# A change to a kernel

A Trainium2 kernel in Tile for eight cores. Each change is traced through the code before it is run; then its result is given, and at the end why.

## The inputs

From the reference program:

~~~python
D_MODEL = 1024
BATCH = 1
SEQ = 512
DEPTH = 2
SB_HEADS = 4
SB_HEAD_DIM = 64
Q_BLOCK = 128
RET_HEADS = 4
RET_QK_DIM = 64
RET_V_DIM = 128
RET_CHUNK = 128
ROPE_BASE = 10000.0
POOL_GROUPS = 4
POOL_GROUP_DIM = 64
POOL_WINDOWS = (2, 4, 8, 16)
N_BRANCHES = 3
D_FF = 2816
EPS = 1e-6
SB_W = SB_HEADS * SB_HEAD_DIM
RET_QK_W = RET_HEADS * RET_QK_DIM
RET_V_W = RET_HEADS * RET_V_DIM
POOL_W = POOL_GROUPS * POOL_GROUP_DIM
SPLITS = (SB_W, SB_W, SB_W, RET_QK_W, RET_QK_W, RET_V_W, RET_V_W, POOL_W, N_BRANCHES * D_MODEL)
D_IN = SB_W * 3 + RET_QK_W * 2 + RET_V_W * 2 + POOL_W + N_BRANCHES * D_MODEL
kernel_name = "hybrid_sb_retention_pool_macaron"
_drawn_inputs = setup_float32
def setup_float32(seed: int = 0) -> dict:
    key = jax.random.key(0)
    ks = jax.random.split(key, 20)
    def w(k, shape, fan_in):
        return jax.random.normal(k, shape, jnp.float32) * (fan_in ** -0.5)
    def gain(k, shape):
        return 1.0 + 0.02 * jax.random.normal(k, shape, jnp.float32)
    return {
        "x": jax.random.normal(ks[0], (BATCH, SEQ, D_MODEL), jnp.float32),
        "g_ffn1": gain(ks[1], (DEPTH, D_MODEL)),
        "w1_ffn1": w(ks[2], (DEPTH, D_MODEL, D_FF), D_MODEL),
        "w3_ffn1": w(ks[3], (DEPTH, D_MODEL, D_FF), D_MODEL),
        "w2_ffn1": w(ks[4], (DEPTH, D_FF, D_MODEL), D_FF),
        "g_mix": gain(ks[5], (DEPTH, D_MODEL)),
        "w_in": w(ks[6], (DEPTH, D_MODEL, D_IN), D_MODEL),
        "w_branch_sb": w(ks[7], (DEPTH, SB_W, D_MODEL), SB_W),
        "w_branch_ret": w(ks[8], (DEPTH, RET_V_W, D_MODEL), RET_V_W),
        "w_branch_pool": w(ks[9], (DEPTH, POOL_W, D_MODEL), POOL_W),
        "w_pool": w(ks[10], (DEPTH, POOL_GROUPS, POOL_GROUP_DIM, POOL_GROUP_DIM), POOL_GROUP_DIM),
        "pool_scale": gain(ks[11], (DEPTH, POOL_W)),
        "w_out": w(ks[12], (DEPTH, D_MODEL, D_MODEL), D_MODEL),
        "g_ffn2": gain(ks[13], (DEPTH, D_MODEL)),
        "w1_ffn2": w(ks[14], (DEPTH, D_MODEL, D_FF), D_MODEL),
        "w3_ffn2": w(ks[15], (DEPTH, D_MODEL, D_FF), D_MODEL),
        "w2_ffn2": w(ks[16], (DEPTH, D_FF, D_MODEL), D_FF),
        "g_final": gain(ks[17], (D_MODEL,)),
    }
def setup_float32(seed=0):
    import zlib
    import numpy as np
    out = dict(_drawn_inputs(seed))
    spreads = {}
    factors = {'g_ffn1': 4.123, 'pool_scale': 20.561, 'g_ffn2': 30.424, 'g_final': 23.808, 'g_mix': 3.659}
    for name, (base, spread) in spreads.items():
        noise = np.random.default_rng([zlib.crc32(name.encode()), seed]).standard_normal(out[name].shape)
        drawn = base * np.exp(spread * noise) if base else spread * noise
        out[name] = __import__('jax').numpy.asarray(drawn.astype(out[name].dtype))
    for name, factor in factors.items():
        out[name] = (out[name] * factor).astype(out[name].dtype)
    return out
def setup_inputs():
    return {k: jnp.asarray(v).astype(jnp.bfloat16) for k, v in setup_float32(0).items()}
~~~

## The kernel

This version passes the check below. Lines that stand in the diff are not repeated here, as marked.

~~~python
import numpy as np
import ml_dtypes
import concourse.bass as bass
from concourse import mybir
BF = mybir.dt.bfloat16
F32 = mybir.dt.float32
AF = mybir.ActivationFunctionType
OP = mybir.AluOpType
GROUPS = [list(range(8))]
MESH = ("core_a", "core_b", "hbm")
D = 1024
S = 512
L = 2
NC = 2
CH = S // NC
OT = CH // 8
NB = CH // 128
FF = 352
FT = [(0, 128), (128, 128), (256, 96)]
EPS = 1e-6
def input_shard_spec():
    return {
        "w1_ffn1": (None, None, MESH), "w3_ffn1": (None, None, MESH), "w2_ffn1": (None, MESH, None),
        "w1_ffn2": (None, None, MESH), "w3_ffn2": (None, None, MESH), "w2_ffn2": (None, MESH, None),
        "w_branch_sb": (None, None, MESH), "w_branch_ret": (None, None, MESH), "w_branch_pool": (None, None, MESH),
        "w_out": (None, MESH, None),
    }
def tables():
    half = 32
    inv = 10000.0 ** (-np.arange(half) / half)
    pos = np.arange(S)
    ang = pos[:, None] * inv[None, :]
    cos = np.concatenate([np.cos(ang), np.cos(ang)], 1).T
    sin = np.concatenate([np.sin(ang), np.sin(ang)], 1).T
    kt = np.zeros((4, 128, 2, S), np.float32)
    qt = np.zeros((8, 128, 2, NC, 128), np.float32)
    for h in range(4):
        lg = np.log(1.0 - 2.0 ** (-5.0 - h))
        dec = np.exp(pos * lg)
        kt[h, :64, 0] = 1.0
        kt[h, 64:, 0] = cos / dec / 8.0
        kt[h, 64:, 1] = sin / dec / 8.0
        for p in range(2):
            for c in range(NC):
                t = c * CH + p * 128 + np.arange(128)
                qt[2 * h + p, :64, 0, c] = 0.125
                qt[2 * h + p, 64:, 0, c] = cos[:, t] * dec[t]
                qt[2 * h + p, 64:, 1, c] = sin[:, t] * dec[t]
    msk = np.zeros((2, 128, 4, 128), np.float32)
    pool = np.zeros((8, 128, 5, 128), np.float32)
    kk, qq = np.arange(128)[:, None], np.arange(128)[None, :]
    for p in range(2):
        for j in range(2):
            dq = p * 128 + qq - (j * 128 + kk)
            msk[p, :, j] = np.where(dq > 0, 0.0, -1e30)
            msk[p, :, 2 + j] = np.where(dq >= 0, 1.0, 0.0)
        for g, win in enumerate((2, 4, 8, 16)):
            for i, (c, blk) in enumerate([(0, 0), (0, 1), (1, 1), (1, 2), (1, 3)]):
                t = c * CH + p * 128 + qq
                s = blk * 128 + kk
                cnt = np.minimum(t + 1, win)
                pool[2 * g + p, :, i] = np.where((s <= t) & (s > t - win), 1.0 / cnt, 0.0) - (s == t)
    swap = np.zeros((128, 128), np.float32)
    for i in range(32):
        swap[96 + i, 64 + i] = -1.0
        swap[64 + i, 96 + i] = 1.0
# ... lines 67 to 113 stand in the diff
        nc.vector.memset(nones[:], -1.0)
        epsb = wp.tile([128, 2], F32, name="epsb")
        nc.vector.memset(epsb[:, 0:1], EPS)
# ... lines 117 to 122 stand in the diff
                e = out
                while len(e.shape) > 2:
                    e = e[:, 0]
                nc.vector.memset(e[0:1, 0:1], 0.0)
            dma(out=out, in_=in_)
        paced = [False]
        def ffn_tiles(l, f):
            W[l][f"f{f}"] = (wp.tile([128, 8, FF], BF, name=f"w1_{l}{f}"), wp.tile([128, 8, FF], BF, name=f"w3_{l}{f}"),
                             wp.tile([128, 3, D], BF, name=f"w2_{l}{f}"))
        def load_ffn(l, f):
            w1, w3, w2 = W[l][f"f{f}"]
            for k0 in (0, 4):
                for t, n in ((w1, "w1"), (w3, "w3")):
                    src = ins[f"{n}_ffn{f}"][l].rearrange("(k p) n -> p k n", p=128)
                    yield 1.2, adma(out=t[:, k0:k0 + 4, :], in_=src[:, k0:k0 + 4, :])
            src = ins[f"w2_ffn{f}"][l]
            for k in range(2):
                yield 0.73, adma(out=w2[:, k, :], in_=src[k * 128:(k + 1) * 128, :])
            yield 0.73, adma(out=w2[0:96, 2, :], in_=src[256:352, :])
        def mix_tiles(l):
            t = (wp.tile([128, 8, 128], BF, name=f"wk{l}"), wp.tile([128, 8, 256], BF, name=f"wv{l}"),
                 wp.tile([128, 8, 256], BF, name=f"wq{l}"), wp.tile([128, 3, 8, 128], BF, name=f"wg{l}"),
                 wp.tile([128, 12, 128], BF, name=f"wb{l}"), wp.tile([128, D], BF, name=f"wo{l}"),
                 wp.tile([128, 128], BF, name=f"wpl{l}"), wp.tile([128, 1], F32, name=f"psc{l}"))
            wb, wpl = t[4], t[6]
            nc.gpsimd.memset(wb[64:128, 0:4, :], 0.0)
            nc.gpsimd.memset(wb[0:64, 8:12, :], 0.0)
            nc.gpsimd.memset(wpl[:], 0.0)
            W[l]["mix"] = t
        def load_mix(l):
            wk, wv, wq, wg, wb, wo, wpl, psc = W[l]["mix"]
            w = ins["w_in"][l].rearrange("(k p) n -> p k n", p=128)
            yield 0.73, adma(out=wk[:, :, 0:64], in_=w[:, :, bass.ds(256 + hh * 64, 64)])
            yield 0.73, adma(out=wk[:, :, 64:128], in_=w[:, :, bass.ds(1024 + hh * 64, 64)])
            yield 0.73, adma(out=wq[:, :, 0:64], in_=w[:, :, bass.ds(hh * 64, 64)])
            yield 0.73, adma(out=wq[:, :, 64:128], in_=w[:, :, bass.ds(768 + hh * 64, 64)])
            yield 1.46, adma(out=wq[:, :, 128:256], in_=w[:, :, bass.ds(1792 + hh * 128, 128)])
            yield 0.73, adma(out=wv[:, :, 0:64], in_=w[:, :, bass.ds(512 + hh * 64, 64)])
            yield 0.73, adma(out=wv[:, :, 64:128], in_=w[:, :, bass.ds(2304 + hh * 64, 64)])
            yield 1.46, adma(out=wv[:, :, 128:256], in_=w[:, :, bass.ds(1280 + hh * 128, 128)])
            if l == 0:
                yield 0.73, adma(out=ktab[:].rearrange("p a b -> p (a b)"), in_=kt_d[bass.ds(hh, 1)].rearrange("o p f -> (o p) f"))
                yield 0.5, adma(out=qtab[:].rearrange("p a b c -> p (a b c)"), in_=qt_d[bass.ds(pid, 1)].rearrange("o p f -> (o p) f"))
                yield 0.9, adma(out=mp[:].rearrange("p a b -> p (a b)"), in_=mp_d[bass.ds(pid, 1)].rearrange("o p f -> (o p) f"))
            yield 0.1, adma(out=wpl[64:128, 64:128], in_=ins["w_pool"][l, bass.ds(hh, 1)].rearrange("o c e -> (o c) e"))
            pscb = wp.tile([128, 1], BF, name=f"pscb{l}")
            yield 0.1, adma(out=pscb[64:128, :], in_=ins["pool_scale"][l, bass.ds(hh * 64, 64)].rearrange("(p o) -> p o", o=1))
            nc.gpsimd.tensor_copy(psc[64:128, :], pscb[64:128, :])
            for b in range(3):
                yield 1.46, adma(out=wg[:, b], in_=w[:, :, bass.ds(2560 + b * D + pid * 128, 128)])
            yield 0.4, adma(out=wb[0:64, 0:4, :], in_=ins["w_branch_sb"][l].rearrange("(h p) n -> p h n", p=64))
            yield 0.73, adma(out=wb[:, 4:8, :], in_=ins["w_branch_ret"][l].rearrange("(h p) n -> p h n", p=128))
            yield 0.4, adma(out=wb[64:128, 8:12, :], in_=ins["w_branch_pool"][l].rearrange("(h p) n -> p h n", p=64))
# ... lines 176 to 182 stand in the diff
            ffn_tiles(l, 2)
        ktab = wp.tile([128, 2, S], F32, name="ktab")
# ... lines 185 to 205 stand in the diff
            s = next(sems)
            inc = cc.remote_dma_broadcast_einops(dst, src, remote_sem=s, **kw)
            cc.wait_inc(s, inc, acquire=[dst])
        clock = [0.0]
        def mm(o, lhs, rhs, start, stop):
            n = 1
            for d in rhs.shape[1:]:
                n *= d
            clock[0] += max(0.03, n / 1950.0 + 0.003)
# ... lines 215 to 235 stand in the diff
                yield 0.1, LIGHT
        def norm_send(c, gi):
            x = xT[c]
            sq = sp.tile([128, 8, OT], BF, name=f"sq{c}", bufs=1)
            nc.scalar.activation(sq[:], x[:], AF.Square)
# ... lines 241 to 247 stand in the diff
            nc.scalar.activation(lg[:], ss[:, 0:OT], AF.Ln, scale=1.0 / D, bias=eps1)
            rs = sp.tile([128, OT], F32, name="rs")
            nc.scalar.activation(rs[:], lg[:], AF.Exp, scale=-0.5)
            hs = sp.tile([128, 8, OT], BF, name=f"hs{c}", bufs=1)
# ... lines 252 to 266 stand in the diff
                    mm(rv[:, k, b * 16:b * 16 + 16], rcv[c][b][:, k * 128:(k + 1) * 128], sel, True, True)
            nc.vector.tensor_tensor(xT[c][:], xT[c][:], rv, OP.add)
            yield from norm_send(c, gi)
        def sigmoid(e, src):
            nc.scalar.activation(e, src, AF.Exp, scale=-1.0)
            nc.scalar.activation(e, e, AF.Ln, bias=one1[:e.shape[0]])
            nc.scalar.activation(e, e, AF.Exp, scale=-1.0)
        def send_partial(c, b, lhs, w, ks):
            snd = sp.tile([128, D], BF, name="snd", bufs=2)
            yps = [ps.tile([128, 512], F32, name="yp", tag="mm", bufs=4) for n in range(2)]
            for part in ((range(ks - 1), [ks - 1]) if ks > 1 else ([0],)):
                for n in range(2):
                    for i in part:
                        mm(yps[n][:], lhs[i], w[i][:, n * 512:(n + 1) * 512], i == 0, i == ks - 1)
            nc.scalar.activation(snd[:, 0:512], yps[0][:], AF.Copy)
            nc.vector.tensor_copy(snd[:, 512:1024], yps[1][:])
            bcast(rcv[c][b][:], snd[:], rearrange="R (S t) f -> S (R t) f", sizes={"t": 16})
        def own_order(t):
            return t.rearrange("p (r b t) -> p r b t", b=NB, t=16)
# ... lines 286 to 294 stand in the diff
            for j, (o, m) in enumerate(FT):
                ab = ps.tile([128, 2, CH], F32, name="ab", tag="mm", bufs=4)
                a = sp.tile([128, CH], F32, name=f"a{c}")
# ... lines 298 to 318 stand in the diff
            hc = sp.tile([128, 8, NB, 128], BF, name="hc", bufs=1)
            for b in range(NB):
                nc.vector.tensor_copy(hc[:, :, b, :].rearrange("p k (r t) -> p r k t", t=OT), h[:, 4 * b:4 * b + 4, :, :])
            kp = ps.tile([128, 2, CH], F32, name="kp", tag="mm", bufs=4)
            for k in range(8):
                mm(kp[:, 0, :].rearrange("p (r t) -> p r t", t=OT), wk[:, k, :], h[:, :, k, :], k == 0, k == 7)
            kraw = sp.tile([128, CH], BF, name="kraw", bufs=1)
            nc.scalar.activation(kraw[:], kp[:, 0, :], AF.Copy)
            myh = sp.tile([128, 8, 128], BF, name="myh", bufs=1)
            nc.vector.tensor_copy(myh[:], hc[:, :, bass.ds(parv, 1), :].rearrange("p k o t -> p k (o t)"))
            qg = ps.tile([128, 4, 128], F32, name="qg", tag="mm", bufs=4)
# ... lines 330 to 372 stand in the diff
            nc.scalar.activation(ev, ev, AF.Exp, scale=-1.0)
# ... lines 374 to 429 stand in the diff
                for k in range(8):
                    mm(g[:, 0, :].rearrange("p (r t) -> p r t", t=OT), wg[:, b, k, :], hT[c][:, :, k, :], k == 0, k == 7)
                gc = sp.tile([128, CH], F32, name=f"gs{c}{b}", bufs=1)
                nc.vector.tensor_scalar(gc[:], g[:, 0, :], -40.0, None, OP.max)
                sigmoid(gc[:], gc[:])
                gates[l, c, b] = gc
                yield 0, FILL
        def mix_b(l, c):
            wk, wv, wq, wg, wb, wo, wpl, psc = W[l]["mix"]
            m = []
            for b in range(3):
                bp = ps.tile([128, 2, CH], F32, name="bp", tag="mm", bufs=4)
                for h in range(4):
                    rhs = yT[c][:, 2 * h:2 * h + 2, 0 if b == 1 else 1, :]
                    mm(bp[:, 0, :].rearrange("p (r t) -> p r t", r=2), wb[:, 4 * b + h, :], rhs, h == 0, h == 3)
                t = gates[l, c, b]
                nc.vector.tensor_tensor(t[:], t[:], bp[:, 0, :], OP.mult)
                m.append(t)
                if b == 1:
# ... lines 449 to 484 stand in the diff
                yield from reduce_norm(c, 2 + l)
                fill = mix_gates(l, c)
                run_later.append(fill)
                yield from mix_a(l, c)
                for _ in fill:
# ... lines 490 to 501 stand in the diff
                    r = next(f, None)
                    if r is None:
                        run_later.remove(f)
                        continue
                    yield r
                    break
                else:
                    yield 0.3, FILL
        over = []
        def whole(c):
# ... lines 512 to 532 stand in the diff
~~~

## The check

Each version is built for the chip and then run in the instruction-level simulator with its race detector on. The run must end, and the outputs must be finite and agree with the reference within bounds. A version can fail by a data race, a semaphore race, a deadlock, NaN or inf, wrong values, a read of memory that it has not written, or a refusal by the build. The simulator fills memory that was never written with NaN and refuses most reads of bytes that still belong to an earlier tile. Tile gives a tile its slot at its first write; tiles of one tag take their slots in the order in which the code first writes them, while other ready work may be reordered; a deadlock over slots is found when the kernel is built. The race detector takes semaphore waits and drains, with what follows from them, as order. Queue order serves between TensorE's matmuls and transposes, except in the row-tile case below; on another engine it does not order a compute instruction's write after an earlier compute instruction's read, whatever the distance. It also counts as data races, when nothing orders them, two engines on one PSUM bank and 32-partition quadrant, reads included; two matmuls from different row tiles of one tiling mode into one bank and quadrant; and two Pool instructions in which different Q7 cores both read or both write the same 16 partitions, the cores being counted from each operand's start partition. A wait on an engine's compute instruction covers its earlier compute instructions. Most reads of SBUF or PSUM bytes last written under another tensor's name are refused, padding included.

## Change 1, to the kernel above

~~~diff
--- before.py
+++ after.py
@@ -67,47 +67,46 @@
     sel = np.zeros((128, 16), np.float32)
     for i in range(128):
         sel[i, i % 16] = 1.0
-    sel2 = np.zeros((128, NB, OT), np.float32)
+    sel2 = np.zeros((128, NB, 4, 128), np.float32)
     for i in range(128):
         for b in range(NB):
-            sel2[i, b, b * 16 + i % 16] = 1.0
+            for a in range(4):
+                sel2[i, b, a, a * 32 + b * 16 + i % 16] = 1.0
+    grp = np.where(kk % 32 == qq % 32, 1.0, 0.0)
     tri = np.where(kk > qq, -1.0, 0.0)
-    cb = np.concatenate([swap, tri, np.eye(128), sel, sel2.reshape(128, -1)], 1)
-    return kt, qt, msk, pool, cb.astype(np.float32)
+    cb = (np.concatenate([swap, tri, np.eye(128), sel], 1), np.concatenate([sel2.reshape(128, -1), grp], 1).astype(np.float32))
+    return kt, qt, msk, pool, cb[0].astype(np.float32), cb[1]
 def kernel(tc, ins, outs):
     nc = tc.nc
     out = outs[0]
     b16 = ml_dtypes.bfloat16
-    kt_np, qt_np, msk_np, pool_np, cb_np = tables()
+    kt_np, qt_np, msk_np, pool_np, cb_np, ce_np = tables()
     NCB = cb_np.shape[1]
     kt_d = nc.inline_tensor(kt_np.reshape(4, 128, 2 * S), name="kt_tab")
     qt_d = nc.inline_tensor(qt_np.reshape(8, 128, 2 * NC * 128), name="qt_tab")
     mp_np = np.concatenate([np.stack([msk_np[i % 2] for i in range(8)]), pool_np], 2)
     mp_d = nc.inline_tensor(mp_np.reshape(8, 128, 9 * 128).astype(b16), name="mp_tab")
     cb_d = nc.inline_tensor(cb_np.astype(b16), name="cb_tab")
+    ce_d = nc.inline_tensor(ce_np.astype(b16), name="ce_tab")
     id_d = nc.inline_tensor(np.eye(128, dtype=np.float32), name="id_tab")
     from contextlib import ExitStack
     with ExitStack() as st:
         wp = st.enter_context(tc.sbuf_pool(name="wp", bufs=1))
         sp = st.enter_context(tc.sbuf_pool(name="sp", bufs=2))
         ps = st.enter_context(tc.psum_pool(name="ps", bufs=1))
-        pid = nc.sync.partition_id()
-        hh = nc.sync.snap(pid // 2)
-        pidv = nc.vector.partition_id()
-        parv = nc.vector.snap(pidv % 2)
         dma = nc.sync.dma_start
+        yT = [wp.tile([128, 8, 2, 128], BF, name=f"yT{c}") for c in range(NC)]
+        xa = yT[0][:].rearrange("p (b r) a t -> p b (r a t)", b=NB)
+        for b in range(NB):
+            dma(out=xa[:, b, :], in_=ins["x"][0, b * 128:(b + 1) * 128, :])
         nc.scalar.preload_act_table_set("natural_log_exp_and_others")
-        xrow = wp.tile([NC * OT, D], BF, name="xrow")
-        for c in range(NC):
-            dma(out=xrow[c * OT:(c + 1) * OT, :], in_=ins["x"][0, bass.ds(c * CH + pid * OT, OT), :])
         cb = wp.tile([128, NCB], BF, name="cb")
         dma(out=cb[:], in_=cb_d[:, :])
         swap, tri, ident = cb[:, 0:128], cb[:, 128:256], cb[:, 256:384]
         sel = cb[:, 384:400]
-        sel2 = cb[:, 400:400 + NB * OT].rearrange("p (b t) -> p b t", b=NB)
         gains = wp.tile([48, 128], BF, name="gains")
         for i, n in enumerate(("g_ffn1", "g_mix", "g_ffn2")):
-            dma(out=gains[16 * i:16 * i + 16, :], in_=ins[n][:, :].rearrange("l (a b) -> (l a) b", b=128))
+            nc.scalar.dma_start(out=gains[16 * i:16 * i + 16, :], in_=ins[n][:, :].rearrange("l (a b) -> (l a) b", b=128))
         ones = wp.tile([128, 128], BF, name="ones")
         nc.vector.memset(ones[:], 1.0)
         nones = wp.tile([128, 128], BF, name="nones")
@@ -117,6 +116,11 @@
         nc.vector.memset(epsb[:, 1:2], 1.0)
         eps1 = epsb[:, 0:1]
         one1 = epsb[:, 1:2]
+        xrow = wp.tile([NC * OT, D], BF, name="xrow")
+        pid = nc.sync.partition_id()
+        hh = nc.sync.snap(pid // 2)
+        pidv = nc.vector.partition_id()
+        parv = nc.vector.snap(pidv % 2)
         W = [dict() for _ in range(L)]
         def adma(out, in_, gate=True):
             if paced[0] and gate:
@@ -176,7 +180,9 @@
             yield 0.73, adma(out=wo[:], in_=ins["w_out"][l])
         def load_last():
             yield 0.2, adma(out=identf[:], in_=id_d[:, :])
-            yield 0.2, adma(out=gfin[:], in_=ins["g_final"][:].rearrange("(o n) -> o n", o=1).broadcast_to([OT, D]))
+            yield 0.8, adma(out=ce[:], in_=ce_d[:, :])
+            for a in range(4):
+                yield 0.1, adma(out=gfin[a * OT:(a + 1) * OT, :], in_=ins["g_final"][a * 256:(a + 1) * 256].rearrange("(o n) -> o n", o=1).broadcast_to([OT, 256]))
         for l in range(L):
             ffn_tiles(l, 1)
             mix_tiles(l)
@@ -185,21 +191,23 @@
         qtab = wp.tile([128, 2, NC, 128], F32, name="qtab")
         mp = wp.tile([128, 9, 128], BF, name="mp")
         identf = wp.tile([128, 128], F32, name="identf")
-        gfin = wp.tile([OT, D], BF, name="gfin")
+        gfin = wp.tile([128, 256], BF, name="gfin")
+        ce = wp.tile([128, NB * 512 + 128], BF, name="ce")
+        sel2 = ce[:, 0:NB * 512].rearrange("p (b a m) -> p b a m", b=NB, a=4)
+        grp = ce[:, NB * 512:]
         neg, caus, band = mp[:, 0:2, :], mp[:, 2:4, :], mp[:, 4:9, :]
-        gp = ps.tile([128, 512], F32, name="gp", tag="sm", bufs=2)
+        gp = ps.tile([128, 512], F32, name="gp", tag="sm", bufs=1)
         gT = wp.tile([128, 6, 8], F32, name="gT")
         hT = [wp.tile([128, 8, 8, OT], BF, name=f"hT{c}") for c in range(NC)]
         rcv = [[wp.tile([128, D], BF, name=f"rcv{c}{b}") for b in range(NB)] for c in range(NC)]
-        yT = [wp.tile([128, 8, 2, 128], BF, name=f"yT{c}") for c in range(NC)]
         xT = [wp.tile([128, 8, OT], F32, name=f"xT{c}") for c in range(NC)]
         Q = [wp.tile([128, 2, 128], BF, name=f"Q{c}") for c in range(NC)]
         for c in range(NC):
             nc.gpsimd.memset(Q[c][:], 0.0)
         kTs = [[wp.tile([128, CH], BF, name=f"kT{l}{c}") for c in range(NC)] for l in range(L)]
-        vNs = [[[wp.tile([128, 256], BF, name=f"vN{l}{c}{b}") for b in range(NB)] for c in range(NC)] for l in range(L)]
+        vNs = [[wp.tile([128, NB, 256], BF, name=f"vN{l}{c}") for c in range(NC)] for l in range(L)]
         shared = [t[:] for t in hT + yT] + [t[:] for r in rcv for t in r]
-        nsem = NC * (3 * L * NB + 3 * L + L + 1)
+        nsem = NC * (3 * L * NB + 3 * L + L + 1) - 1
         cc = st.enter_context(tc.collective(replica_groups=GROUPS, shared_outs=shared, sems=nsem))
         sems = iter(cc.sems)
         def bcast(dst, src, **kw):
@@ -215,21 +223,18 @@
             nc.tensor.matmul(o, lhs, rhs, start=start, stop=stop)
         def run(streams):
             live = [dict(g=g, ready=r, rank=0, i=i) for i, (g, r) in enumerate(streams)]
-            last = None
             while live:
                 now = [s for s in live if s["ready"] <= clock[0] + 1e-9]
                 if not now:
                     clock[0] = min(s["ready"] for s in live)
                     continue
-                s = min(now, key=lambda s: (s["rank"], s is not last, s["i"]))
+                s = min(now, key=lambda s: (s["rank"], s["i"]))
                 try:
                     d, s["rank"] = next(s["g"])
                     s["ready"] = clock[0] + d
-                    if s["rank"] == 1:
-                        last = s
                 except StopIteration:
                     live.remove(s)
-        HEAVY, LIGHT, FILL = 1, 0, 2
+        HEAVY, LIGHT, FILL, CONT = 2, 0, 3, 1
         done = {}
         def until(key):
             while key not in done:
@@ -241,7 +246,7 @@
             xg = sp.tile([128, 8, OT], F32, name=f"xg{c}", bufs=1)
             nc.vector.tensor_tensor(xg[:], x[:], gT[:, gi, :].unsqueeze(2).broadcast_to([128, 8, OT]), OP.mult)
             yield 0.7, LIGHT
-            ss = ps.tile([128, 512], F32, name="ss", tag="sm", bufs=2)
+            ss = ps.tile([128, 512], F32, name="ss", tag="sm", bufs=1)
             for k in range(8):
                 mm(ss[:, 0:OT], ones[:], sq[:, k, :], k == 0, k == 7)
             lg = sp.tile([128, OT], F32, name="lg")
@@ -252,15 +257,38 @@
             nc.vector.tensor_tensor(hs[:], xg[:], rs[:].unsqueeze(1).broadcast_to([128, 8, OT]), OP.mult)
             bcast(hT[c][:], hs[:], repeat="R p k t -> S p R k t")
             yield 3.2, HEAVY
-        def start(c):
-            xp = ps.tile([128, 512], F32, name="xp", tag="sm", bufs=2)
+        def load_rows(c):
+            xp = ps.tile([128, 512], F32, name="xp", tag="sm", bufs=1)
             xv = xp[:, 0:8 * OT].rearrange("p (k t) -> p k t", k=8)
             for k in range(8):
                 mm(xv[:, k, :], xrow[:, k * 128:(k + 1) * 128], ident[0:NC * OT, c * OT:(c + 1) * OT], True, True)
             nc.vector.tensor_copy(xT[c][:], xv)
-            yield from norm_send(c, 0)
+        hA = sp.tile([128, 8, CH], BF, name="hA", tag="hc", bufs=1)
+        def start_whole():
+            xs = yT[1][:].rearrange("p (b r) a t -> p b (r a t)", b=NB)
+            st2 = sp.tile([128, 2 * NB], F32, name="st2", bufs=1)
+            for b in range(NB):
+                a = st2[:, b:b + 1]
+                r = st2[:, NB + b:NB + b + 1]
+                if b == 0:
+                    nc.scalar.activation(xs[:, b, :], xa[:, b, :], AF.Square, accum_out=a)
+                else:
+                    nc.vector.scalar_tensor_tensor(xs[:, b, :], xa[:, b, :], 1.0, xa[:, b, :], OP.mult, OP.mult, accum_out=a)
+                nc.scalar.activation(r, a, AF.Ln, scale=1.0 / D, bias=eps1)
+                nc.scalar.activation(r, r, AF.Exp, scale=-0.5)
+                nc.vector.tensor_scalar(xs[:, b, :], xa[:, b, :], r, None, OP.mult)
+            for b in range(NB):
+                for q in range(2):
+                    tp = ps.tile([128, 4, 128], F32, name="tp", tag="mm", bufs=4)
+                    for k in range(4):
+                        mm(tp[:, k, :], xs[:, b, (4 * q + k) * 128:(4 * q + k + 1) * 128], ident, True, True)
+                    if q == 0:
+                        nc.vector.tensor_tensor(hA[:, 4 * q:4 * q + 4, b * 128:(b + 1) * 128], tp[:], gT[:, 0, 4 * q:4 * q + 4].unsqueeze(2).broadcast_to([128, 4, 128]), OP.mult)
+                    else:
+                        for k in range(4):
+                            nc.scalar.activation(hA[:, 4 * q + k, b * 128:(b + 1) * 128], tp[:, k, :], AF.Copy, scale=gT[:, 0, 4 * q + k:4 * q + k + 1])
         def reduce_norm(c, gi):
-            rp = ps.tile([128, 512], F32, name="rp", tag="sm", bufs=2)
+            rp = ps.tile([128, 512], F32, name="rp", tag="sm", bufs=1)
             rv = rp[:, 0:8 * OT].rearrange("p (k t) -> p k t", k=8)
             for b in range(NB):
                 for k in range(8):
@@ -286,9 +314,11 @@
         def by_block(t):
             return t.rearrange("p b (r t) -> p r b t", t=16)
         def ffn(l, f, c):
+            ensure(l, f"f{f}")
             w1, w3, w2 = W[l][f"f{f}"]
             u = sp.tile([128, 3, NB, 128], BF, name=f"u{c}", bufs=1)
             pend = None
+            hk = [hA[:, k, :] if (l, f, c) == (0, 1, 0) else hT[c][:, :, k, :] for k in range(8)]
             def tail(j, m, a, s, ab):
                 nc.vector.scalar_tensor_tensor(a[:m], a[:m], 0.5, s[:m], OP.mult, OP.mult)
                 nc.vector.tensor_tensor(by_block(u[:m, j]), own_order(a[:m]), own_order(ab[:m, 1, :]), OP.mult)
@@ -298,21 +328,23 @@
                 s = sp.tile([128, CH], F32, name=f"s{c}")
                 for i, w in enumerate((w1, w3)):
                     for k in range(8):
-                        mm(ab[:m, i, :].rearrange("p (r t) -> p r t", t=OT), w[:, k, o:o + m], hT[c][:, :, k, :], k == 0, k == 7)
+                        o_ = ab[:m, i, :] if len(hk[k].shape) == 2 else ab[:m, i, :].rearrange("p (r t) -> p r t", t=OT)
+                        mm(o_, w[:, k, o:o + m], hk[k], k == 0, k == 7)
                     if i == 0:
-                        nc.vector.tensor_scalar(a[:m], ab[:m, 0, :], -40.0, None, OP.max)
-                        sigmoid(s[:m], a[:m])
+                        yield 0, CONT
                         if pend:
                             tail(*pend)
-                        yield 0, HEAVY
+                nc.vector.tensor_scalar(a[:m], ab[:m, 0, :], -40.0, None, OP.max)
+                sigmoid(s[:m], a[:m])
                 pend = (j, m, a, s, ab)
-                yield (0.4 if j == 2 else 0), HEAVY
+                yield (0.6 if j == 2 else 0), (CONT if j == 2 else HEAVY)
             tail(*pend)
             for b in range(NB):
                 send_partial(c, b, [u[:m, j, b, :] for j, (o, m) in enumerate(FT)],
                              [w2[:m, j, :] for j, (o, m) in enumerate(FT)], 3)
-                yield (0 if b == 0 else 2.3), (HEAVY if b == 0 else LIGHT)
+                yield (0 if b == 0 else 2.3), (CONT if b == 0 else LIGHT)
         def mix_a(l, c):
+            ensure(l, "mix")
             wk, wv, wq, wg, wb, wo, wpl, psc = W[l]["mix"]
             nkb = NB * (c + 1)
             h = hT[c]
@@ -330,43 +362,49 @@
             for i in range(2):
                 for k in range(8):
                     mm(qg[:, i, :], wq[:, k, i * 128:(i + 1) * 128], myh[:, k, :], k == 0, k == 7)
-                if i == 0:
-                    qraw = sp.tile([128, 128], BF, name="qraw", bufs=1)
-                    nc.scalar.activation(qraw[:], qg[:, 0, :], AF.Copy)
+            qraw = sp.tile([128, 128], BF, name="qraw", bufs=1)
+            nc.scalar.activation(qraw[:], qg[:, 0, :], AF.Copy)
             gm = sp.tile([128, 128], F32, name=f"gm{c}", bufs=1)
             nc.vector.tensor_scalar(gm[:], qg[:, 1, :], -40.0, None, OP.max)
-            mm(kp[:, 1, :], swap, kraw[:], True, True)
-            mm(qg[:, 2, :], swap, qraw[:], True, True)
+            yield 0, CONT
+            vp = ps.tile([128, NB, 256], F32, name="vp", tag="mm", bufs=4)
+            for b in range(NB):
+                for k in range(8):
+                    mm(vp[:, b, :], hc[:, k, b, :], wv[:, k, :], k == 0, k == 7)
+                if b == 0:
+                    mm(kp[:, 1, :], swap, kraw[:], True, True)
+                    mm(qg[:, 2, :], swap, qraw[:], True, True)
             kT = kTs[l][c]
             t0 = slice(c * CH, (c + 1) * CH)
-            r1 = sp.tile([128, CH], F32, name="r1", bufs=1)
-            r2 = sp.tile([128, CH], F32, name="r2", bufs=1)
-            nc.vector.tensor_tensor(r1[:], kp[:, 0, :], ktab[:, 0, t0], OP.mult)
-            nc.vector.tensor_tensor(r2[:], kp[:, 1, :], ktab[:, 1, t0], OP.mult)
-            nc.vector.tensor_tensor(kT[:], r1[:], r2[:], OP.add)
             q1 = sp.tile([128, 128], F32, name="q1", bufs=1)
             q2 = sp.tile([128, 128], F32, name="q2", bufs=1)
             nc.vector.tensor_tensor(q1[:], qg[:, 0, :], qtab[:, 0, c, :], OP.mult)
             nc.vector.tensor_tensor(q2[:], qg[:, 2, :], qtab[:, 1, c, :], OP.mult)
             nc.vector.tensor_tensor(Q[c][0:64, 0, :], q1[0:64], q2[0:64], OP.add)
             nc.vector.tensor_tensor(Q[c][64:128, 1, :], q1[64:128], q2[64:128], OP.add)
-            vp = ps.tile([128, NB, 256], F32, name="vp", tag="mm", bufs=4)
-            for b in range(NB):
-                for k in range(8):
-                    mm(vp[:, b, :], hc[:, k, b, :], wv[:, k, :], k == 0, k == 7)
-                nc.scalar.activation(vNs[l][c][b][:], vp[:, b, :], AF.Copy)
-            yield 0, LIGHT
+            r1 = sp.tile([128, CH], F32, name="r1", bufs=1)
+            r2 = sp.tile([128, CH], F32, name="r2", bufs=1)
+            nc.vector.tensor_tensor(r1[:], kp[:, 0, :], ktab[:, 0, t0], OP.mult)
+            nc.vector.tensor_tensor(r2[:], kp[:, 1, :], ktab[:, 1, t0], OP.mult)
+            nc.vector.tensor_tensor(kT[:], r1[:], r2[:], OP.add)
+            nc.scalar.activation(vNs[l][c][:], vp[:], AF.Copy)
+            sg = sp.tile([128, 128], F32, name="sg", bufs=1)
+            sigmoid(sg[:], gm[:])
+            yield 0.5, LIGHT
             if c:
-                yield from until(("z", l, c - 1))
+                yield from until(("att", l, c - 1))
             kTa = [kTs[l][j // NB][:, (j % NB) * 128:(j % NB) * 128 + 128] for j in range(nkb)]
-            vN = [vNs[l][j // NB][j % NB] for j in range(nkb)]
-            zz = ps.tile([128, 4, 2, 128], F32, name="zz", tag="at", bufs=1)
+            vN = [vNs[l][j // NB][:, j % NB, :] for j in range(nkb)]
+            zz = ps.tile([128, 4, 128], F32, name="zz", bufs=1)
+            rr = ps.tile([128, 4, 128], F32, name="rr", bufs=1)
             for j in range(nkb):
                 d = j - (nkb - 2)
-                mm(zz[:, j].rearrange("p a b -> p (a b)"), kTa[j], Q[c][:].rearrange("p a b -> p (a b)"), True, d < 0)
+                mm(zz[:, j, :], kTa[j], Q[c][:, 0, :], True, d < 0)
                 if d >= 0:
-                    mm(zz[:, j, 0, :], ident, neg[:, d, :], False, True)
-            z = zz[:, 0:nkb, 0, :]
+                    mm(zz[:, j, :], ident, neg[:, d, :], False, True)
+            for j in range(nkb):
+                mm(rr[:, j, :], kTa[j], Q[c][:, 1, :], True, True)
+            z = zz[:, 0:nkb, :]
             e = sp.tile([128, 4, 128], F32, name="e", bufs=1)
             ev = e[:, 0:nkb, :]
             nc.scalar.activation(ev, z, AF.Abs)
@@ -374,56 +412,50 @@
             nc.scalar.activation(ev, ev, AF.Ln, bias=one1)
             pr = sp.tile([128, 4, 128], BF, name="pr", bufs=1)
             if nkb > 2:
-                nc.vector.tensor_copy(pr[:, 0:nkb - 2, :], zz[:, 0:nkb - 2, 1, :])
-            nc.vector.tensor_tensor(pr[:, nkb - 2:nkb, :], zz[:, nkb - 2:nkb, 1, :], caus, OP.mult)
+                nc.vector.tensor_copy(pr[:, 0:nkb - 2, :], rr[:, 0:nkb - 2, :])
+            nc.vector.tensor_tensor(pr[:, nkb - 2:nkb, :], rr[:, nkb - 2:nkb, :], caus, OP.mult)
+            nc.vector.tensor_tensor(gm[:], gm[:], sg[:], OP.mult)
             yield 0.9, LIGHT
-            if c:
-                yield from until(("att", l, c - 1))
-            yp = ps.tile([128, 4, 128], F32, name="yq", tag="sm", bufs=2)
+            yp = ps.tile([128, 4, 128], F32, name="yq", bufs=1)
             for j in range(nkb):
                 mm(yp[:, 1, :], vN[j][:, 128:256], pr[:, j, :], j == 0, j == nkb - 1)
             ys = sp.tile([128, 2, 128], BF, name="ys")
             pb = [(0, 0), (1, 1)] if c == 0 else [(2, 1), (3, 2), (4, 3)]
             for i, (t, j) in enumerate(pb):
                 mm(yp[:, 2, :], vN[j][:, 0:128], band[:, t, :], i == 0, i == len(pb) - 1)
+            y2 = sp.tile([128, 128], BF, name="y2", bufs=1)
+            nc.scalar.activation(y2[:], yp[:, 1, :], AF.Square)
+            pd = sp.tile([128, 128], BF, name="pd", bufs=1)
+            nc.vector.tensor_copy(pd[:], yp[:, 2, :])
             spl = sp.tile([128, 4, 128], BF, name="spl", bufs=1)
             nc.vector.scalar_tensor_tensor(spl[:, 0:nkb, :], z, 0.0, ev, OP.max, OP.add)
             lb = sp.tile([128, 4, 128], F32, name="lb", bufs=1)
             nc.vector.scalar_tensor_tensor(lb[:, 0:nkb, :], z, 0.0, ev, OP.min, OP.subtract)
-            done["z", l, c] = 1
-            pd = sp.tile([128, 128], BF, name="pd", bufs=1)
-            nc.vector.tensor_copy(pd[:], yp[:, 2, :])
-            y2 = sp.tile([128, 128], BF, name="y2", bufs=1)
-            nc.scalar.activation(y2[:], yp[:, 1, :], AF.Square)
-            sg = sp.tile([128, 128], F32, name="sg", bufs=1)
-            sigmoid(sg[:], gm[:])
-            yield 0.8, LIGHT
-            af = ps.tile([128, 4, 128], F32, name="af", tag="sm", bufs=2)
+            yield 0.9, LIGHT
+            mm(yp[:, 0, :], ones[:], y2[:], True, True)
+            mm(yp[:, 3, :], wpl[:], pd[:], True, True)
             for j in range(nkb):
                 for i in range(j, nkb):
-                    mm(af[:, j, :], tri if i == j else nones[:], spl[:, i, :], i == j, i == nkb - 1)
-            nc.vector.tensor_tensor(lb[:, 0:nkb, :], lb[:, 0:nkb, :], af[:, 0:nkb, :], OP.add)
+                    mm(rr[:, j, :], tri if i == j else nones[:], spl[:, i, :], i == j, i == nkb - 1)
+            nc.vector.tensor_tensor(lb[:, 0:nkb, :], lb[:, 0:nkb, :], rr[:, 0:nkb, :], OP.add)
+            lr = sp.tile([128, 128], F32, name="lr", bufs=1)
+            nc.scalar.activation(lr[:], yp[:, 0, :], AF.Ln, scale=1.0 / 128, bias=eps1)
+            nc.scalar.activation(lr[:], lr[:], AF.Exp, scale=-0.5)
             wt = sp.tile([128, 4, 128], BF, name="wt", bufs=1)
             nc.scalar.activation(wt[:, 0:nkb, :], lb[:, 0:nkb, :], AF.Exp)
-            yp2 = ps.tile([128, 4, 128], F32, name="yq2", tag="sm", bufs=2)
-            mm(yp2[:, 0, :], ones[:], y2[:], True, True)
-            mm(yp2[:, 1, :], wpl[:], pd[:], True, True)
-            nc.vector.tensor_tensor(gm[:], gm[:], sg[:], OP.mult)
-            lr = sp.tile([128, 128], F32, name="lr", bufs=1)
-            nc.scalar.activation(lr[:], yp2[:, 0, :], AF.Ln, scale=1.0 / 128, bias=eps1)
-            nc.scalar.activation(lr[:], lr[:], AF.Exp, scale=-0.5)
-            nc.scalar.activation(ys[64:128, 1, :], yp2[64:128, 1, :], AF.Copy, scale=psc[64:128, :])
+            nc.scalar.activation(ys[64:128, 1, :], yp[64:128, 3, :], AF.Copy, scale=psc[64:128, :])
             nc.vector.tensor_tensor(gm[:], gm[:], lr[:], OP.mult)
             nc.vector.tensor_tensor(ys[:, 0, :], gm[:], yp[:, 1, :], OP.mult)
-            yield 1.0, LIGHT
+            yield 1.3, LIGHT
             for j in range(nkb):
-                mm(yp[:, 0, :], vN[j][:, 0:128], wt[:, j, :], j == 0, j == nkb - 1)
-            nc.vector.tensor_copy(ys[0:64, 1, :], yp[0:64, 0, :])
+                mm(rr[:, 0, :], vN[j][:, 0:128], wt[:, j, :], j == 0, j == nkb - 1)
+            nc.vector.tensor_copy(ys[0:64, 1, :], rr[0:64, 0, :])
+            bcast(yT[c][:], ys[:], repeat="R p a t -> S p R a t")
             done["att", l, c] = 1
-            bcast(yT[c][:], ys[:], repeat="R p a t -> S p R a t")
-            yield 2.5, HEAVY
+            yield 2.8, HEAVY
         gates = {}
         def mix_gates(l, c):
+            ensure(l, "mix")
             wg = W[l]["mix"][3]
             for b in range(3):
                 g = ps.tile([128, 2, CH], F32, name="gt", tag="mm", bufs=4)
@@ -449,36 +481,45 @@
                     nc.vector.tensor_tensor(m[0][:], m[0][:], m[1][:], OP.add)
             mg = sp.tile([128, NB, 128], BF, name="mg", bufs=1)
             nc.vector.tensor_tensor(by_block(mg[:]), own_order(m[0][:]), own_order(m[2][:]), OP.add)
-            yield 0.6, HEAVY
+            yield 0.6, CONT
             for b in range(NB):
                 send_partial(c, b, [mg[:, b, :]], [wo[:]], 1)
             yield 2.3, LIGHT
+        xN = [sp.tile([128, 256], F32, name=f"xN{c}", tag=f"xN{c}", bufs=1) for c in range(NC)]
+        def to_rows(c):
+            ensure(1, "last")
+            yp = ps.tile([128, 512], F32, name="fx", tag="sm", bufs=1)
+            for a in range(4):
+                for k in range(2):
+                    mm(yp[a * 32:a * 32 + 32, k * 128:(k + 1) * 128], xT[c][:, 2 * a + k, :], identf[:], True, True)
+            nc.vector.tensor_copy(xN[c][:], yp[:, 0:256])
+            clock[0] += 1.6
         def finish(c):
-            acc = sp.tile([OT, 2], F32, name="acc")
-            junk = sp.tile([OT, 512], BF, name="junk", bufs=1)
-            yps = []
-            for n in range(2):
-                yp = ps.tile([128, 512], F32, name="fy", tag="mm", bufs=4)
-                for b in range(NB):
-                    mm(yp[:OT, :], sel2[:, b, :], rcv[c][b][:, n * 512:(n + 1) * 512], b == 0, False)
-                for k in range(4):
-                    mm(yp[:OT, k * 128:(k + 1) * 128], xT[c][:, 4 * n + k, :], identf[:], False, k == 3)
-                nc.scalar.activation(junk[:], yp[:OT, :], AF.Square, accum_out=acc[:, n:n + 1])
-                yps.append(yp)
-            sm = sp.tile([OT, 1], F32, name="sm1")
-            nc.vector.tensor_tensor(sm[:], acc[:, 0:1], acc[:, 1:2], OP.add)
-            nc.scalar.activation(sm[:], sm[:], AF.Ln, scale=1.0 / D, bias=eps1[:OT])
-            nc.scalar.activation(sm[:], sm[:], AF.Exp, scale=-0.5)
-            o = sp.tile([OT, D], BF, name="o", bufs=1)
-            for n in range(2):
-                sl = slice(n * 512, (n + 1) * 512)
-                nc.vector.scalar_tensor_tensor(o[:, sl], yps[n][:OT, :], sm[:], gfin[:, sl], OP.mult, OP.mult)
-            na = 128 // OT
+            yp = ps.tile([128, 512], F32, name="fy", tag="sm", bufs=1)
+            for b in range(NB):
+                for a in range(4):
+                    mm(yp[:, 0:256], sel2[:, b, a, :], rcv[c][b][:, a * 256:(a + 1) * 256], b + a == 0, b + a == NB + 2)
+            nc.vector.tensor_tensor(xN[c][:], xN[c][:], yp[:, 0:256], OP.add)
+            junk = sp.tile([128, 256], F32, name="junk", tag="r1", bufs=1)
+            acc = sp.tile([128, 2], F32, name="acc")
+            nc.scalar.activation(junk[:], xN[c][:], AF.Square, accum_out=acc[:, 0:1])
+            accb = sp.tile([128, 2], BF, name="accb")
+            nc.vector.tensor_copy(accb[:, 0:1], acc[:, 0:1])
+            nc.vector.tensor_tensor(accb[:, 1:2], acc[:, 0:1], accb[:, 0:1], OP.subtract)
+            yield 0.9, LIGHT
+            sy = ps.tile([128, 512], F32, name="fs", tag="sm", bufs=1)
+            mm(sy[:, 0:1], grp, accb[:, 0:1], True, False)
+            mm(sy[:, 0:1], grp, accb[:, 1:2], False, True)
+            nc.scalar.activation(acc[:, 1:2], sy[:, 0:1], AF.Ln, scale=1.0 / D, bias=eps1)
+            nc.scalar.activation(acc[:, 1:2], acc[:, 1:2], AF.Exp, scale=-0.5)
+            o = sp.tile([128, 256], BF, name="o", tag="kraw", bufs=1)
+            nc.vector.scalar_tensor_tensor(o[:], xN[c][:], acc[:, 1:2], gfin[:], OP.mult, OP.mult)
             fin = hT[c][:].rearrange("p r k t -> p r (k t)")
-            bcast(fin, o[:], repeat="R t (a f) -> S (a t) R f", sizes={"a": na})
-            dst = out[0, c * CH:(c + 1) * CH, :].rearrange("(r t) (a f) -> a t r f", t=OT, a=na)
-            for a in range(na):
+            bcast(fin, o[:], repeat="R p f -> S p R f")
+            dst = out[0, c * CH:(c + 1) * CH, :].rearrange("(r t) (a f) -> a t r f", t=OT, a=4)
+            for a in range(4):
                 dma(out=dst[a], in_=fin[a * OT:(a + 1) * OT])
+        run_later = []
         def chunk(c):
             for l in range(L):
                 yield from ffn(l, 1, c)
@@ -490,12 +531,13 @@
                     yield 0, HEAVY
                 yield from mix_b(l, c)
                 yield from reduce_norm(c, 4 + l)
+                if l + 1 == L:
+                    to_rows(c)
                 yield from ffn(l, 2, c)
                 if l + 1 < L:
                     yield from reduce_norm(c, l + 1)
                 else:
-                    finish(c)
-        run_later = []
+                    yield from finish(c)
         def filler():
             while len(over) < NC:
                 for f in list(run_later):
@@ -512,21 +554,32 @@
             yield from chunk(c)
             over.append(c)
         def loader():
-            for d, _ in load_ffn(0, 1):
-                pass
+            ld = load_ffn(0, 1)
+            for _ in range(4):
+                next(ld)
+            yield 0.0, LIGHT
             paced[0] = True
-            yield 0.0, LIGHT
-            for g, pace in ((load_mix(0), 1.2), (load_ffn(0, 2), 1.8), (load_ffn(1, 1), 2.2), (load_mix(1), 2.2), (load_ffn(1, 2), 2.2), (load_last(), 2.0)):
+            for key, g, pace in (((0, "f1"), ld, 1.2), ((0, "mix"), load_mix(0), 1.2), ((0, "f2"), load_ffn(0, 2), 1.8), ((1, "f1"), load_ffn(1, 1), 2.2),
+                                 ((1, "mix"), load_mix(1), 2.2), ((1, "f2"), load_ffn(1, 2), 2.2), ((1, "last"), load_last(), 2.0)):
                 for d, _ in g:
                     yield d * pace, LIGHT
+                done[key] = 1
+                yield 0, LIGHT
+        def ensure(*key):
+            while key not in done:
+                next(weights)
+        weights = loader()
         E = mybir.EngineType
         with tc.manual_schedule(engines={E.PE, E.Activation, E.DVE, E.Pool}):
-            ld = loader()
-            next(ld)
+            next(weights)
+            for c in range(NC):
+                dma(out=xrow[c * OT:(c + 1) * OT, :], in_=ins["x"][0, bass.ds(c * CH + pid * OT, OT), :])
             nc.tensor.matmul(gp[:, 0:48], gains[:], ident[0:48, 0:48], start=True, stop=True)
             nc.vector.tensor_copy(gT[:].rearrange("p a b -> p (a b)"), gp[:, 0:48])
-            for c in range(NC):
-                for _ in start(c):
-                    pass
+            start_whole()
+            load_rows(1)
+            for _ in norm_send(1, 0):
+                pass
+            load_rows(0)
             clock[0] = 0.0
-            run([(whole(0), 0.0), (whole(1), 2.0), (filler(), 0.0), (ld, 0.0)])
+            run([(whole(0), 0.0), (whole(1), 5.0), (filler(), 0.0), (weights, 0.0)])
~~~

### Trace

1. Hunks in order.
- tables(): `sel2` becomes [128,2,4,128], `grp` is new, and constants split into cb (400 columns) and ce (1152).
- Set-up: `yT` is created early, `xa` views yT[0], `gains` load from the scalar queue, and `xrow` and `pid` move.
- load_last: `ce` and a [128,256] `gfin` in four slices.
- PSUM: tag sm goes to 1 buffer, zz to one bank, with rr and yq separate. `nsem` drops by 1.
- run(): `last` goes and rank CONT comes.
- start becomes load_rows plus start_whole; `hA` uses tag hc.
- ffn, mix_a: reordered, `ensure` added.
- finish: `to_rows`, `xN`, `junk` on tag r1, `o` on tag kraw. loader keeps `done` keys.

2. PSUM banks. sm 1, mm 4, zz 1 ([128,4,128] F32 is 2 KiB), rr 1, yq 1: eight, exactly the eight banks per partition that the Trainium skill's PSUM page gives.

3. Is tag sm with one buffer ever held across a yield? gp is read by the gT copy; xp by the xT copy; ss by `lg`; rp by the add before norm_send; fx by the xN copy; fy by the add before the 0.9 yield; fs by the Ln. Each last read is written before the next sm tile's first write. No cycle.

4. Does mm with four buffers suffice now that `tail(*pend)` comes after `yield 0, CONT`? At that yield a chunk holds two ab tiles, with rank 1 and delay 0. The other chunk can then run only LIGHT or another ready CONT. LIGHT segments of mix_a use zz, rr and yq. A CONT of the other may be the 0.6 wait: its tail frees its ab, then two yp tiles: 2+2=4. mix_a holds kp and qg at its CONT and then takes vp: 3, plus at most one pending ab of the other chunk at HEAVY, 4. Both mid-j and mix_a at CONT together would need a HEAVY start while a CONT is ready, which `min(... s["rank"] ...)` excludes.

5. zz, rr, yq between chunks. Chunk 1 waits for `("att", l, c - 1)`, set after chunk 0's last rr read. The other direction: can chunk 0 reach layer 1's zz before chunk 1 leaves layer 0's? Chunk 0 has two ffn calls between, each 48 matmuls at about 0.134 plus 12 at about 0.27, near 10 µs, plus waits of 2.3, 0.7 and 3.2. Chunk 1 starts its first ffn in chunk 0's gaps and trails by about 10 µs; its attention steps are LIGHT and go first. The margin is near 30 µs.

6. yT[0] and yT[1] as staging. "p (b r) a t -> p b (r a t)" with b=2 gives r=4, 4·2·128=1024 columns. Rows b·128.. of x fill chunk 0. Question: can a remote yT broadcast land while this core still reads xa or xs? A peer sends yT[0] only after reduce_norm, which needs rcv[0] from every core. This core sends rcv[0] after its ffn reads hA, which needs every tp matmul, hence every xs write and xa read. For yT[1] the rcv[1] sends follow ffn(0,1,1) matmuls, later on TensorE than the transposes, and a DVE copy later than the xa reads. Closed by `bcast(rcv[c][b][:], snd[:], ...)` and its wait.

7. start_whole values. a is the sum of squares per token; r is exp(-0.5·ln(a/D+eps)); xs is bf16. tp[:, k, :] = xs slice transposed by ident. hA[:, 4q+k, b·128+t] is in natural token order; hT's (r t) with r·32+t is the same order, so `own_order` holds. gT[:,0] is g_ffn1 of layer 0. ACT writes xs[:,0,:] first and DVE overwrites it after r, a tracked dependence. DVE's `accum_out` on `scalar_tensor_tensor` is new; the VectorE page names an op that also writes out its accumulator, but the Trainium skill does not say how this call combines values. A sum is the plain reading.

8. hT[0] loses its first broadcast. `hk` selects hA only for (0,1,0); the first other read, mix_a(0,0), follows reduce_norm's broadcast. Semaphores: per chunk 12 rcv, 6 norm, 2 yT, 1 fin = 21; 42 minus the missing start is 41, matching `- 1`.

9. hA and hc share one slot, both 4096 bytes. Chunk 0's mix_a comes after all its hA reads, and chunk 1's trails. Free.

10. mix_a. zz groups: Q[:,0] starts, neg accumulates at once, no other start between. rr: scores are read into pr, then the tri/nones groups overwrite with `i == j` starts; `lb` reads them; then rr[:,0,:] is rewritten. yp columns 1, 2, 0, 3 are complete groups each, so clearing bits harms nothing. vNs is a [128,2,256] tile and `vN[j][:, 128:256]` indexes an AP of [128,256]. gm is multiplied by sg once.

11. Loader. Four `next(ld)` issue w1 and w3 halves; w2 comes in the loop, and `ensure(0,"f1")` drains it. `ensure` stops once the key is set, so it never steps an exhausted generator, and the generator is not re-entered. The paced memset of gfin slices starts at partitions 0, 32, 64 and 96, each followed by its DMA.

12. to_rows. Outputs at partitions 32a, [32,256]: lhsT xT[:,2a+k,:], column tiles in one bank, K=128. The TensorE page allows column starts 0/32/64/96, and the PSUM page allows different column tiles in one bank. Every group is start and stop, and the two groups of one quadrant are on disjoint columns. `xT[c]` holds the residual before ffn2, not written again.

13. finish. Sum over (b,a): start at b+a=0, stop at 1+3=4=NB+2. Row a·32+b·16+i%16 matches xN rows and columns a·256. accb holds high and low bf16 parts; grp sums p%32 classes, 1/D scales. fin [128,8,256] matches "R p f -> S p R f"; dst[a] is [32,8,256]. junk 1024 bytes fits r1, o 512 bytes fits kraw. ce and identf are loaded by `ensure(1, "last")` first.

14. Space: gfin −1536, cb −128, o and junk −3072, ce +2304, xN +2048, small tiles a few bytes: no growth.

15. Weighing: no fault was found. The riskiest new access is the staging in shared yT, closed by the rcv exchange of step 6; next the DVE accumulator and the column tiles at 96. A pass is forecast.

Verdict before the run: it passes the check (chance of passing: 79 in 100).

### Result

The version passed the check.

## Why change 1 passed

A near version read memory that it had not written, or went out of bounds:

~~~text
concourse.bass_interp.WorkerFailure: Worker process crashed during simulation: 2 (exit code 1), 3 (exit code 1), 6 (exit code 1), 7 (exit code 1)
Worker 2 raised RuntimeError: Attempt to read data for sbuf tensor wg0_132 (id: 20) accessed memory that's uninitialized
(The other workers' errors are in this exception's `raised`, and on stderr.)
~~~

From that version to this one:

~~~diff
--- before.py
+++ after.py
@@ -315,4 +315,5 @@
             return t.rearrange("p b (r t) -> p r b t", t=16)
         def ffn(l, f, c):
+            ensure(l, f"f{f}")
             w1, w3, w2 = W[l][f"f{f}"]
             u = sp.tile([128, 3, NB, 128], BF, name=f"u{c}", bufs=1)
@@ -344,4 +345,5 @@
                 yield (0 if b == 0 else 2.3), (CONT if b == 0 else LIGHT)
         def mix_a(l, c):
+            ensure(l, "mix")
             wk, wv, wq, wg, wb, wo, wpl, psc = W[l]["mix"]
             nkb = NB * (c + 1)
@@ -454,4 +456,5 @@
         gates = {}
         def mix_gates(l, c):
+            ensure(l, "mix")
             wg = W[l]["mix"][3]
             for b in range(3):
@@ -485,4 +488,5 @@
         xN = [sp.tile([128, 256], F32, name=f"xN{c}", tag=f"xN{c}", bufs=1) for c in range(NC)]
         def to_rows(c):
+            ensure(1, "last")
             yp = ps.tile([128, 512], F32, name="fx", tag="sm", bufs=1)
             for a in range(4):
@@ -556,11 +560,17 @@
             yield 0.0, LIGHT
             paced[0] = True
-            for g, pace in ((ld, 1.2), (load_mix(0), 1.2), (load_ffn(0, 2), 1.8), (load_ffn(1, 1), 2.2), (load_mix(1), 2.2), (load_ffn(1, 2), 2.2), (load_last(), 2.0)):
+            for key, g, pace in (((0, "f1"), ld, 1.2), ((0, "mix"), load_mix(0), 1.2), ((0, "f2"), load_ffn(0, 2), 1.8), ((1, "f1"), load_ffn(1, 1), 2.2),
+                                 ((1, "mix"), load_mix(1), 2.2), ((1, "f2"), load_ffn(1, 2), 2.2), ((1, "last"), load_last(), 2.0)):
                 for d, _ in g:
                     yield d * pace, LIGHT
+                done[key] = 1
+                yield 0, LIGHT
+        def ensure(*key):
+            while key not in done:
+                next(weights)
+        weights = loader()
         E = mybir.EngineType
         with tc.manual_schedule(engines={E.PE, E.Activation, E.DVE, E.Pool}):
-            ld = loader()
-            next(ld)
+            next(weights)
             for c in range(NC):
                 dma(out=xrow[c * OT:(c + 1) * OT, :], in_=ins["x"][0, bass.ds(c * CH + pid * OT, OT), :])
@@ -573,3 +583,3 @@
             load_rows(0)
             clock[0] = 0.0
-            run([(whole(0), 0.0), (whole(1), 5.0), (filler(), 0.0), (ld, 0.0)])
+            run([(whole(0), 0.0), (whole(1), 5.0), (filler(), 0.0), (weights, 0.0)])
~~~

The weak place is the weight loading. In the passing version only `for _ in range(4): next(ld)` runs before the compute code. Every later weight load is issued when the generator `weights` is stepped, and `run` steps it by the estimate in `clock[0]`. Program order between a load and the matmul that reads its tile is therefore only a matter of pacing unless something forces it.

The lines that force it are `ensure(l, f"f{f}")`, `ensure(l, "mix")` in `mix_a` and in `mix_gates`, and `ensure(1, "last")`. Each loops `next(weights)` until the loader has passed `done[key] = 1`, so every `adma` of that group stands in the code before the first reader, and Tile can then order the read after the DMA.

The near version lacks exactly these calls and the keys. Its message names `wg0_132`, the gate weights of layer 0, which `load_mix` fills late (`wg[:, b]`). The only line that reads this tile is the gate matmul in `mix_gates`, and `load_mix` writes the whole tile, so a gate matmul of layer 0 stood in the code before its load; the message does not name the instruction. The rule, a refused read of unwritten bytes, comes from the message. `mix_b` has no call of its own but follows `mix_a` and the drained `fill`, so its weights are loaded.

The trace in hindsight. The forecast was right. Step 11 decided it: it tied w2 to `ensure(0,"f1")`, but did not name the gate weights; step 13 closed `ce` and `identf`.

Step 4's count, "mix_a holds kp and qg at its CONT and then takes vp: 3, plus at most one pending ab of the other chunk at HEAVY, 4", stands. Step 5 is wrong in one detail, "Chunk 1 starts its first ffn in chunk 0's gaps": `run` gives each stream `rank=0` at first, so from 5.0 the first part of `whole(1)` goes ahead of a chunk 0 that is ready at CONT. Step 4 leaves this case out; it takes one ab beside chunk 0's two, 2+1=3, and does no harm.

Step 5 rested on estimated timing ("The margin is near 30 µs"), a guess. Step 8's count, 12+6+2+1=21 a chunk and 41 in all, agrees with `nsem` and the printed calls. The pass settles, in the simulator, the DVE `accum_out`, the column tiles and the staging in `yT`; on a chip these are not run.

To carry over. When a load generator is stepped by a pacing clock, check that the code before each reader of its tiles forces the generator past that tile's load, for every group and every reader.
